# A change to a kernel

A Trainium2 kernel in raw Bass. Each change is traced through the code before it is run; then its result is given, and at the end why.

## The inputs

From the reference program:

~~~python
D_MODEL = 1024
BATCH = 1
SEQ = 512
DEPTH = 1
CTX_LEN = 256
GRID_W = 64
A_HEADS = 8
A_DH = 64
A_DV = 2 * A_DH
A_WIDTH = A_HEADS * A_DV
H_HEADS = 8
H_DK = 128
H_DV = 128
H_WIDTH = H_HEADS * H_DV
CHUNK = 64
Q_BLOCK = 128
ROPE_BASE = 10000.0
EPS = 1e-6
IN_COLS = (
    ("attn_k", A_HEADS * 2 * A_DH),
    ("attn_v", A_WIDTH),
    ("hgrn_i", H_WIDTH),
    ("hgrn_f_fwd", H_HEADS * H_DK),
    ("hgrn_f_bwd", H_HEADS * H_DK),
    ("attn_q", A_HEADS * 2 * A_DH),
    ("hgrn_q", H_HEADS * H_DK),
    ("attn_z", A_WIDTH),
    ("hgrn_z", H_WIDTH),
    ("merge_gate", 2 * D_MODEL),
)
IN_WIDTH = (4 * A_HEADS * A_DH + A_WIDTH + H_WIDTH + 3 * H_HEADS * H_DK
            + A_WIDTH + H_WIDTH + 2 * D_MODEL)
kernel_name = "hybrid_diffattn_hgrn2_dit_layer"
_drawn_inputs = setup_inputs
def setup_inputs(seed: int = 0) -> dict:
    key = jax.random.key(seed)
    ks = jax.random.split(key, 24)
    D = D_MODEL
    def nrm(k, shape, s):
        return jax.random.normal(k, shape, jnp.float32) * s
    return {
        "x": nrm(ks[0], (BATCH, SEQ, D), 1.0),
        "c": nrm(ks[1], (BATCH, D), 1.0),
        "ctx": nrm(ks[2], (BATCH, CTX_LEN, D), 1.0),
        "c_ctx": nrm(ks[3], (D,), 1.0),
        "w_mod": nrm(ks[4], (DEPTH, D, 3 * D), D ** -0.5),
        "b_mod": nrm(ks[5], (DEPTH, 3 * D), 0.02),
        "norm_gain": 1.0 + nrm(ks[6], (DEPTH, D), 0.02),
        "w_in": nrm(ks[7], (DEPTH, D, IN_WIDTH), D ** -0.5),
        "q_norm_gain": 1.0 + nrm(ks[8], (DEPTH, A_DH), 0.02),
        "k_norm_gain": 1.0 + nrm(ks[9], (DEPTH, A_DH), 0.02),
        "lambda_q1": nrm(ks[10], (DEPTH, A_DH), 0.1),
        "lambda_k1": nrm(ks[11], (DEPTH, A_DH), 0.1),
        "lambda_q2": nrm(ks[12], (DEPTH, A_DH), 0.1),
        "lambda_k2": nrm(ks[13], (DEPTH, A_DH), 0.1),
        "subln_gain": 1.0 + nrm(ks[14], (DEPTH, A_DV), 0.02),
        "hgrn_lb_fwd": nrm(ks[15], (DEPTH + 1, H_HEADS * H_DK), 0.5),
        "hgrn_lb_bwd": nrm(ks[16], (DEPTH + 1, H_HEADS * H_DK), 0.5),
        "hgrn_norm_gain": 1.0 + nrm(ks[17], (DEPTH, H_DV), 0.02),
        "w_br_attn": nrm(ks[18], (DEPTH, A_WIDTH, D), A_WIDTH ** -0.5),
        "w_br_hgrn": nrm(ks[19], (DEPTH, H_WIDTH, D), H_WIDTH ** -0.5),
        "w_out": nrm(ks[20], (DEPTH, D, D), D ** -0.5),
    }
def setup_inputs(seed=0):
    import zlib
    import numpy as np
    out = dict(_drawn_inputs(seed))
    spreads = {}
    factors = {'b_mod': 3.099,
     'norm_gain': 7.153,
     'q_norm_gain': 8.0,
     'k_norm_gain': 8.0,
     'lambda_q1': 8.0,
     'lambda_q2': 4.428,
     'subln_gain': 8.0,
     'hgrn_lb_fwd': 8.0,
     'hgrn_lb_bwd': 8.0,
     'hgrn_norm_gain': 8.0}
    for name, (base, spread) in spreads.items():
        noise = np.random.default_rng([zlib.crc32(name.encode()), seed]).standard_normal(out[name].shape)
        drawn = base * np.exp(spread * noise) if base else spread * noise
        out[name] = jnp.asarray(drawn.astype(out[name].dtype))
    for name, factor in factors.items():
        out[name] = (out[name] * factor).astype(out[name].dtype)
    return out
~~~

## The kernel

This version passes the check below. Parts that the changes do not touch are left out, as marked.

~~~python
from contextlib import ExitStack
import concourse.bass as bass
from concourse import mybir
F32 = mybir.dt.float32
F32R = mybir.dt.float32r
I32 = mybir.dt.int32
ALU = mybir.AluOpType
ACT = mybir.ActivationFunctionType
AX = mybir.AxisListType
P = 128
D = 1024
KB = D // P
TC = 256
TL = 512
T = TC + TL
HEADS = 8
PAIRS = HEADS // 2
DH = 64
CH = 128
LEVELS = 7
NCH = TL // CH
UC = 256
# ... lines 23 to 25 left out
COL = {"attn_k": 0, "attn_v": 1024, "hgrn_i": 2048, "hgrn_f": 3072, "hgrn_b": 4096, "attn_q": 5120,
       "hgrn_q": 6144, "attn_z": 7168, "hgrn_z": 8192, "gate_a": 9216, "gate_h": 10240}
LAT = slice(TC, T)
CTX = slice(0, TC)
A_UNIT = 4 * PAIRS + 4
M_UNIT = A_UNIT + 4 * PAIRS + 4
O_UNIT = M_UNIT + 12
N_UNIT = O_UNIT + 4
MOD_UNITS = 8
GATE_UNITS = 4
# ... lines 36 to 51 left out
M_ORDER = ["gh0", "gh1", "ba0", "bh0", "gh2", "ba1", "bh1", "gh3", "ba2", "bh2", "ba3", "bh3"]
GATE_BLOCK = 2 * len(M_ORDER)
OUT_BLOCK = GATE_BLOCK + 2
class Chain:
    def __init__(self, eng, sem):
        self.eng, self.sem, self.n = eng, sem, 0
# ... lines 58 to 61 left out
def hybrid_layer(nc, a, out):
    with ExitStack() as ctx:
        block = None
        def sem(name):
            return ctx.enter_context(nc.semaphore(name))
        base = (nc.sbuf_base + 63) // 64 * 64
        at = [base]
        def place(name, shape, dt=F32, offset=None):
            size = 1
            for d in shape[1:]:
                size *= d
            size *= 4
            if offset is None:
                offset = at[0]
                at[0] += (size + 31) // 32 * 32
            return nc.alloc_sbuf_tensor_at(name, shape, dt, offset=offset)
        hTh = place("hTh", [P, KB, T], F32R)
        hTl = place("hTl", [P, KB, T], F32R)
        wraw = [place(f"wraw{i}", [P, KB, UC]) for i in range(2)]
        wh = [place(f"wh{i}", [P, KB, UC], F32R) for i in range(2)]
        wl = [place(f"wl{i}", [P, KB, UC], F32R) for i in range(2)]
        ident = place("ident", [P, P])
        gate = place("gate", [P, D])
        mhalf = place("mhalf", [P, 16])
        scT = place("scT", [P, KB, 2])
        bmT = place("bmT", [P, 16])
# ... lines 88 to 90 left out
        lb = place("lb", [P, 2, HEADS])
        om = place("om", [P, 2, HEADS])
        nom = place("nom", [P, 2, HEADS])
# ... lines 94 to 101 left out
        nmax = place("nmax", [P, 8, 2])
        esum = place("esum", [P, 8, 2])
        coef = place("coef", [P, 8, 2])
        ssA = place("ssA", [P, 8])
        eA = place("eA", [P, 8])
        rrA = place("rrA", [P, 8])
        ssn = place("ssn", [P, 8])
        rrn = place("rrn", [P, 8])
# ... lines 110 to 115 stand in the diff
        o = R + K16
        qs = place("qs", [P, 2, TL], offset=o)
        sig = place("sig", [P, 2, 2, T], offset=o + 4096)
        zh = place("zh", [P, HEADS, TL], offset=o)
        o += K16
        K_ = place("K_", [P, 2, 2, T], offset=o); o += 12288
        Q_ = place("Q_", [P, 2, 2, TL], offset=o); o += 8192
        totE = place("totE", [P, 2, 2, T], offset=o); o += 12288
# ... lines 124 to 129 left out
        masks = place("masks", [P, LEVELS + 1, CH], I32, offset=R + 6 * K16)
        oTA = place("oTA", [P, HEADS, TL], offset=R + K16)
        zA = place("zA", [P, HEADS, TL], offset=R + 2 * K16)
        ga = place("ga", [P, KB, TL], offset=R + 3 * K16)
        o2 = R + 3 * K16
        qn = place("qn", [P, 10, UC], offset=o2); o2 += 10240
# ... lines 136 to 141 left out
        VA = place("VA", [P, 6, UC], offset=o2); o2 += 6144
        qT = place("qT", [P, 2, TL], offset=o2); o2 += 4096
        kT = place("kT", [P, 2, T], offset=o2); o2 += 6144
        E_ = place("E_", [P, 2, T], offset=o2); o2 += 6144
        W_ = place("W_", [P, T], offset=o2); o2 += 3072
        WT = place("WT", [P, T], offset=o2); o2 += 3072
        on = place("on", [P, P], offset=o2); o2 += 512
        junk = place("junk", [P, P], offset=o2); o2 += 512
# ... lines 150 to 159 left out
        ytmp = place("ytmp", [P, 2, 2, UC], offset=R + 6 * K16)
        PB = [ctx.enter_context(nc.psum_tensor(f"PB{i}", [P, 512], F32)) for i in range(2)]
        PX = ctx.enter_context(nc.psum_tensor("PX", [P, 6, 512], F32))
# ... lines 163 to 171 stand in the diff
        hi_ready = sem("hi_ready")
        lo_ready = sem("lo_ready")
        mod_used = sem("mod_used")
        gate_used = sem("gate_used")
        blk_ready = [sem(f"blk_ready{i}") for i in range(2)]
        blk_free = [sem(f"blk_free{i}") for i in range(2)]
        dve_chain = sem("dve_chain")
        act_chain = sem("act_chain")
# ... lines 180 to 188 left out
        xT_used = sem("xT_used")
        h_split = sem("h_split")
# ... lines 191 to 223 left out
        t1_ready = sem("t1_ready")
        qn_ready = sem("qn_ready")
# ... lines 226 to 231 stand in the diff
        wT_ready = sem("wT_ready")
        wT_copied = sem("wT_copied")
# ... lines 234 to 236 left out
        onA_ready = sem("onA_ready")
        oTA_ready = sem("oTA_ready")
        oTA_done = sem("oTA_done")
# ... lines 240 to 250 left out
        w_in = a["w_in"][0]
        w_mod = a["w_mod"][0]
        def unit_source(n):
            def cols(m, c0):
                return m[:, c0:c0 + UC].rearrange("(k p) c -> p k c", p=P)
# ... lines 256 to 260 left out
            if n < M_UNIT:
                n -= A_UNIT
# ... lines 263 to 269 stand in the diff
                    return cols(w_in, COL["gate_h"] + UC * j)
                return cols(a["w_br_attn"][0] if kind == "ba" else a["w_br_hgrn"][0], UC * j)
            return cols(a["w_out"][0], UC * (n - O_UNIT))
# ... lines 273 to 290 stand in the diff
                        if u < 2:
                            sp.wait_ge(lo_ready, O_UNIT - 1 + u)
                        else:
                            sp.wait_ge(gate_used, u - 1)
                        c0 = 2 * D + u * UC
# ... lines 296 to 302 stand in the diff
                    sp.wait_ge(lo_ready, n - 1)
                sp.dma_start(wraw[n % 2][:], unit_source(n)).then_inc(raw_ready[n % 2], 16)
            sp.wait_ge(m_ready, 8)
            sp.dma_start(xb[:], a["x"][0].rearrange("(t p) d -> p t d", p=P)).then_inc(xb_in, 16)
            ov = out[0].rearrange("(t p) d -> p t d", p=P)
            for n in range(8):
                sp.wait_ge(o_ready, n + 1)
# ... lines 310 to 314 left out
        def _(pe):
# ... lines 316 to 319 left out
            def feature_block(dst, s, cb, cols, ks=range(KB), yh=hTh, yl=hTl):
                c = slice(cb * P, cb * P + P)
                for k in ks:
                    last = mm3(dst, wh[s][:, k, c], wl[s][:, k, c], yh[:, k, cols], yl[:, k, cols],
                               k == 0, k == KB - 1)
                return last
# ... lines 326 to 331 left out
            def open_block(b, n):
                if not (isinstance(n, int) and n == 0):
# ... lines 334 to 347 stand in the diff
                if g >= 2:
                    pe.wait_ge(xT_used, g - 1)
# ... lines 350 to 353 left out
            def h_proj(p, s):
                b, n = hblock(p, s)
                j = -1 if s < 3 else (s - 3) // 3
# ... lines 357 to 364 stand in the diff
                        last = token_tile(PB[b][:, i * UC:(i + 1) * UC], ws, 2 * s + i)
                elif s in (5, 8):
                    for cb in range(2):
                        last = feature_block(PB[b][:, cb * UC:(cb + 1) * UC], ws, cb, CTX)
                else:
                    cb = (s - 3) % 3 if s < 9 else s - 9
                    last = feature_block(PB[b][:, :], ws, cb, LAT)
                last.then_inc(blk_ready[b], 1)
# ... lines 373 to 422 left out
            def h_core(c, s):
# ... lines 424 to 433 left out
                else:
                    h_kv(c, 2)
# ... lines 436 to 443 stand in the diff
                    h_proj(p, s)
                    if s == 0 and p > 1:
# ... lines 446 to 448 left out
            for s in range(11):
                if s < 3:
                    h_proj(PAIRS, s)
                else:
                    b, n = hblock(PAIRS, s)
                    u, cb = divmod(s - 3, 2)
                    if cb == 0:
                        pe.wait_ge(lo_ready, 4 * PAIRS + u + 1)
                    open_block(b, n)
                    feature_block(PB[b][:, :], u % 2, cb, LAT).then_inc(blk_ready[b], 1)
                if s == 0:
                    h_outT(PAIRS - 2, 0)
                    h_outT(PAIRS - 2, 1)
# ... lines 462 to 477 stand in the diff
            def ga_proj(s, ks):
                b, n = ablock(PAIRS, s)
                u, cb = divmod(s - 3, 2)
                if ks == 0:
                    if cb == 0:
                        pe.wait_ge(lo_ready, A_UNIT + 4 * PAIRS + u + 1)
# ... lines 484 to 487 left out
            def a_qkT(c, h):
# ... lines 489 to 493 left out
                        pe.wait_ge(oT_done, 2 * PAIRS)
                        pe.wait_ge(kv_used, 4 * PAIRS)
# ... lines 496 to 504 stand in the diff
                h, qt = divmod(j, 4)
                if j == 0:
# ... lines 507 to 522 stand in the diff
            def a_pv(c, j):
# ... lines 524 to 536 stand in the diff
                    proj(1)
# ... lines 538 to 554 stand in the diff
                if s == 4:
                    h_outT(PAIRS - 1, 0)
# ... lines 557 to 560 left out
            for s in range(10):
                if s < 3:
                    a_slot(PAIRS - 1, s, lambda ks: a_proj(PAIRS, s, ks))
# ... lines 564 to 569 stand in the diff
                pe.wait_ge(lo_ready, n + 1)
                for cb in range(2):
                    b, cnt = mblock(2 * i + cb)
# ... lines 573 to 575 left out
                    else:
                        ready, yh, yl = (yA_ready, yAh, yAl) if what[:2] == "ba" else (yH_ready, yHh, yHl)
                        for k in range(KB):
                            pe.wait_ge(ready, k + 1)
                            last = feature_block(PB[b][:, :], n % 2, cb, slice(0, TL), [k], yh, yl)
                    last.then_inc(blk_ready[b], 1)
# ... lines 582 to 588 stand in the diff
                    last = nc.tensor.matmul(PB[b][:, (u % 2) * UC:(u % 2 + 1) * UC], scb[:, k, :],
                                            wraw[u % 2][:, k, :], start=(k == 0), stop=(k == KB - 1))
                last.then_inc(gate_used, 1)
            pe.wait_ge(m_ready, 8)
            for i in range(4):
                pe.wait_ge(lo_ready, O_UNIT + i + 1)
                for half in range(2):
                    b, cnt = mblock(OUT_BLOCK + 2 * i + half)
# ... lines 597 to 600 left out
                    last.then_inc(blk_ready[b], 1)
        @block.scalar
# ... lines 603 to 623 stand in the diff
                link(f(sqx[:], xt[:, t, :], ACT.Square, accum_out=ssx[:, t:t + 1]))
            act.sem_inc(ssx_ready, 1)
            act.wait_ge(lbd_ready, 1)
# ... lines 627 to 632 stand in the diff
                n = TC if c else TL
                act.wait_ge(xT_ready, g + 1)
                if g >= 2:
# ... lines 636 to 643 stand in the diff
                if s < 3:
# ... lines 645 to 647 left out
                    f(V[:, 2 * s:2 * s + 2, :], PB[b][:, :].rearrange("p (t c) -> p t c", t=2),
                      ACT.Copy).then_inc(v_ready, 1)
                    act.wait_ge(v_ready, 3 * c + s + 1)
                    act.sem_inc(blk_free[b], 1)
# ... lines 652 to 680 left out
            def h_square(c, h):
# ... lines 682 to 684 left out
                for ch in range(NCH):
                    last = f(mixQ[:, h, ch * P:ch * P + P], LV[h][:, ch * P:ch * P + P], ACT.Square,
                             accum_out=ssH[:, h, ch:ch + 1])
# ... lines 688 to 704 left out
            HI_AT = {2: 1, 5: 2, 8: 3, 10: 4}
# ... lines 706 to 712 stand in the diff
                hi_after(0, 0, s, {5: 2, 8: 3, 10: 4})
# ... lines 714 to 748 left out
            f(lame[:], lame[:], ACT.Exp).then_inc(lame_ready, 1)
            def a_evac(p, s):
                b, n = ablock(p, s)
                act.wait_ge(blk_ready[b], n + 1)
                if s < 3:
                    if not (isinstance(p, int) and p == 1):
                        act.wait_ge(pv_ready, 8 * (p - 1))
                    f(VA[:, 2 * s:2 * s + 2, :], PB[b][:, :].rearrange("p (t c) -> p t c", t=2),
# ... lines 757 to 766 stand in the diff
                        act.wait_ge(tab_ready, 1)
                    f(rtmp[:, 0, :], PB[b][:, :], ACT.Copy)
                    link(f(rtmp[:, 1, :], PB[b][:, :], ACT.Square))
                    act.sem_inc(blk_free[b], 1)
# ... lines 771 to 786 stand in the diff
                f(WT[:], WB[:, 0:768], ACT.Copy).then_inc(wT_copied, 1)
            def a_exp(c, j):
                for m in range(2):
# ... lines 790 to 803 stand in the diff
                if s >= 2:
# ... lines 805 to 814 stand in the diff
                        a_evac(p, s)
# ... lines 816 to 824 stand in the diff
                act.wait_ge(blk_ready[b], n + 1)
                f(ga[:, s - 3, :], PB[b][:, :], ACT.Copy).then_inc(ga_ready, 1)
                act.wait_ge(ga_ready, s - 2)
                act.sem_inc(blk_free[b], 1)
            for s in range(10):
# ... lines 830 to 832 left out
                if 0 < s < 3:
# ... lines 834 to 850 stand in the diff
            f(ga[:], ga[:], ACT.Sigmoid).then_inc(gasig_ready, 1)
            act.wait_ge(onA_ready, 8 * PAIRS)
            act.wait_ge(oTA_done, 8 * PAIRS)
            for k in range(KB):
                f(ysig[:, k, :], zA[:, k, :], ACT.Sigmoid).then_inc(ysig_ready, 1)
            for i, what in enumerate(M_ORDER):
                if what[:2] == "gh":
# ... lines 858 to 860 left out
                    for cb in range(2):
                        b, cnt = mblock(2 * i + cb)
# ... lines 863 to 865 left out
                        act.sem_inc(blk_free[b], 1)
                if i + 2 < len(M_ORDER):
                    m_hi(i + 2)
            for i in range(4):
                if i < 2:
                    b, c0 = mblock(2 * (10 + i) + 1)
                    act.wait_ge(blk_ready[b], c0 + 1)
                else:
# ... lines 874 to 880 stand in the diff
            link = Chain(dve, dve_chain)
            v = nc.vector
            def bc(ap, shape):
# ... lines 884 to 889 stand in the diff
            dve.wait_ge(rrx_ready, 1)
            for t in range(6):
                v.tensor_scalar(xt[:, t, :], xt[:, t, :], rrx[:, t:t + 1], None, ALU.mult).then_inc(xn_ready, 1)
            dve.wait_ge(mod_used, MOD_UNITS)
# ... lines 894 to 898 left out
            for g in range(2 * KB):
                k, c = divmod(g, 2)
                n = TC if c else TL
                cols = CTX if c else LAT
                dve.wait_ge(xT_used, g + 1)
                link(v.tensor_copy(hTh[:, k, cols], htmp[:, g % 2, 0:n]))
                v.tensor_tensor(hTl[:, k, cols], htmp[:, g % 2, 0:n], hTh[:, k, cols].bitcast(F32),
                                ALU.subtract).then_inc(h_split, 1)
            def halves(ap, l, which):
                return ap.rearrange("p (n two b) -> p n two b", two=2, b=1 << l)[:, :, which, :]
            def h_qmul(p, i):
                b, n = hblock(p, 9 + i)
                dve.wait_ge(qsig_ready, 2 * p + i + 1)
# ... lines 912 to 925 stand in the diff
                    link(v.tensor_tensor(mixK[:, h, :], K_[:, h, 0, LAT], K_[:, h, 1, LAT], ALU.add))
# ... lines 927 to 973 left out
            def h_slot(c, s):
# ... lines 975 to 983 left out
                elif s == 10:
                    h_states(c, 2)
# ... lines 986 to 1001 stand in the diff
                if s >= 3:
                    b, n = hblock(PAIRS, s)
                    dve.wait_ge(zsig_ready, s - 2)
                    v.tensor_tensor(zh[:, s - 3, :], PB[b][:, :], zh[:, s - 3, :], ALU.mult).then_inc(zh_ready, 1)
                    dve.wait_ge(zh_ready, s - 2)
                    dve.sem_inc(blk_free[b], 1)
            h_norm(PAIRS - 1, 0)
            h_norm(PAIRS - 1, 1)
# ... lines 1010 to 1016 stand in the diff
                v.tensor_tensor(cosg[:, i, :, :], cosg[:, i, :, :], bc(g, [P, 4, DH]), ALU.mult)
                for x_ in range(2):
                    for h in range(2):
                        lo = 32 * x_ + 16 * h
                        src = 32 * x_ + 16 * (1 - h)
# ... lines 1022 to 1024 left out
            v.tensor_reduce(lame[:], rtmp_lam[:, 0:4:2, :], AX.X, ALU.add).then_inc(lamd_ready, 1)
            dve.wait_ge(lame_ready, 1)
            link(v.tensor_tensor(lamv[:], lame[:, 1:2], lame[:, 0:1], ALU.subtract))
# ... lines 1028 to 1046 stand in the diff
                    v.tensor_tensor(dst.rearrange("p t (g d) -> p (t g) d", d=DH), g3(rtmp[:, 2, :]),
                                    bc(gqk[:, 1:2, :], [P, 8, DH]), ALU.mult).then_inc(qn_ready, 1)
                    return
                v.tensor_tensor(g3(rtmp[:, 2, :]), g3(rtmp[:, 0, :]), bc(rrn[:].unsqueeze(2), [P, 8, DH]),
                                ALU.mult).then_inc(u_ready, 1)
# ... lines 1052 to 1060 left out
                dve.wait_ge(t1_ready, i + 1)
                v.tensor_tensor(dst, rtmp[:, 3, :].rearrange("p (t c) -> p t c", t=2),
                                rtmp[:, 1, :].rearrange("p (t c) -> p t c", t=2), ALU.add).then_inc(qn_ready, 1)
# ... lines 1064 to 1070 stand in the diff
                link(v.reciprocal(coef[:, j, 0:1], esum[:, j, 1:2]))
                link(v.tensor_tensor(coef[:, j, 1:2], coef[:, j, 0:1], esum[:, j, 0:1], ALU.mult))
                link(v.tensor_scalar(coef[:, j, 0:1], coef[:, j, 1:2], lamv[:, 0:1], None, ALU.mult))
# ... lines 1074 to 1076 left out
                v.scalar_tensor_tensor(W_[:], E_[:, 1, :], coef[:, j, 0:1], E_[:, 0, :],
                                       ALU.mult, ALU.add).then_inc(w_ready, 1)
            def a_norm(c, j):
# ... lines 1080 to 1100 stand in the diff
            a_norm(PAIRS - 1, 7)
            dve.wait_ge(oTA_ready, 8 * PAIRS)
            dve.wait_ge(oTA_done, 8 * PAIRS)
# ... lines 1104 to 1157 left out
        def _(pool):
# ... lines 1159 to 1187 left out
            def a_rsqrt(c, j):
                pool.wait_ge(sqA_ready, 8 * c + j + 1)
                link(g.tensor_scalar(rrA[:, j:j + 1], ssA[:, j:j + 1], 1.0 / P, None, ALU.mult))
# ... lines 1191 to 1228 stand in the diff
            a_rsqrt(PAIRS - 1, 7)
            for n in range(M_UNIT + 1, N_UNIT):
# ... lines 1231 to 1234 left out
def shape_constants():
    import numpy as np
    i = np.arange(CH)
    masks = np.zeros((CH, LEVELS + 1, CH), np.int32)
# ... lines 1239 to 1266 left out
~~~

## The check

Each version is built for the chip and then run in the instruction-level simulator with its race detector on. The run must end, and the outputs must be finite and agree with the reference within bounds. A version can fail by a data race, a semaphore race, a deadlock, NaN or inf, wrong values, a read of memory that it has not written, or a refusal by the build. The simulator fills memory that was never written with NaN and refuses most reads of bytes that still belong to an earlier tile.

## Change 1, to the kernel above

~~~diff
--- before.py
+++ after.py
@@ -110,6 +110,8 @@
         R = (at[0] + 63) // 64 * 64
         K16 = 16384
         oTH = place("oTH", [P, HEADS, TL], offset=R)
+        wmod = [place(f"wmod{u}", [P, KB, UC], offset=R + k * 8192) for u, k in
+                enumerate((0, 1, 5, 7, 8, 9, 10, 11))]
         xt = place("xt", [P, 6, D], offset=R + K16)
         htmp = place("htmp", [P, 2, TL], offset=R + 3 * K16)
         sqx = place("sqx", [P, D], offset=R + 3 * K16 + 4096)
@@ -163,9 +165,12 @@
         LV = [PX[:, i, :] for i in range(2)]
         X = [PX[:, 2:4, :].rearrange("p a b -> p (a b)"),
              PX[:, 4:6, :].rearrange("p a b -> p (a b)")]
-        SB = PX[:, 0:4, :]
-        WB = PX[:, 4:6, :].rearrange("p a b -> p (a b)")
+        SB = PX[:, 0:3, :].rearrange("p a b -> p (a b)")
+        WB = PX[:, 3:5, :].rearrange("p a b -> p (a b)")
+        OB = PX[:, 5, :]
         const_in = sem("const_in")
+        c_in = sem("c_in")
+        mod_in = [sem(f"mod_in{u}") for u in range(MOD_UNITS)]
         x_in = sem("x_in")
         xb_in = sem("xb_in")
         raw_ready = [sem(f"raw_ready{i}") for i in range(2)]
@@ -226,6 +231,7 @@
         qkT_ready = sem("qkT_ready")
         qkT_copied = sem("qkT_copied")
         s_ready = sem("s_ready")
+        s_shared = sem("s_shared")
         max_ready = sem("max_ready")
         exp_ready = sem("exp_ready")
         w_ready = sem("w_ready")
@@ -263,7 +269,7 @@
                 p, j = divmod(n, 4)
                 if n >= 4 * PAIRS:
                     return cols(w_in, COL["gate_a"] + UC * (n - 4 * PAIRS))
-                return cols(w_in, COL[("attn_z", "attn_q", "attn_k", "attn_v")[j]] + UC * p)
+                return cols(w_in, COL[("attn_q", "attn_k", "attn_z", "attn_v")[j]] + UC * p)
             if n < O_UNIT:
                 kind, j = M_ORDER[n - M_UNIT][:2], int(M_ORDER[n - M_UNIT][2])
                 if kind == "gh":
@@ -273,18 +279,11 @@
         block = ctx.enter_context(nc.Block())
         @block.sync
         def _(sp):
-            small = [(ident[:], a["ident"]), (masks[:], a["masks"]),
-                     (scT[:, :, 0], a["c"][0].rearrange("(k p) -> p k", p=P)),
-                     (scT[:, :, 1], a["c_ctx"].rearrange("(k p) -> p k", p=P))]
-            for dst, src in small:
-                sp.dma_start(dst, src, allow_slow_non_contiguous=True).then_inc(const_in, 16)
             sp.dma_start(xt[:, 0:2, :], a["ctx"][0].rearrange("(t p) d -> p t d", p=P)).then_inc(x_in, 16)
             sp.dma_start(xt[:, 2:6, :], a["x"][0].rearrange("(t p) d -> p t d", p=P)).then_inc(x_in, 16)
             for u in range(MOD_UNITS):
-                if u >= 2:
-                    sp.wait_ge(mod_used, u - 1)
-                sp.dma_start(wraw[u % 2][:], w_mod[:, u * UC:(u + 1) * UC].rearrange("(k p) c -> p k c", p=P)
-                             ).then_inc(raw_ready[u % 2], 16)
+                sp.dma_start(wmod[u][:], w_mod[:, u * UC:(u + 1) * UC].rearrange("(k p) c -> p k c", p=P)
+                             ).then_inc(mod_in[u], 16)
             for n in range(N_UNIT):
                 if n == O_UNIT:
                     for u in range(GATE_UNITS):
@@ -296,7 +295,7 @@
                         sp.dma_start(wraw[u % 2][:], w_mod[:, c0:c0 + UC].rearrange("(k p) c -> p k c", p=P)
                                      ).then_inc(raw_ready[u % 2], 16)
                 if n < 2:
-                    sp.wait_ge(mod_used, MOD_UNITS - 1 + n)
+                    pass
                 elif O_UNIT <= n < O_UNIT + 2:
                     sp.wait_ge(gate_used, GATE_UNITS - 1 + n - O_UNIT)
                 else:
@@ -334,14 +333,14 @@
                     pe.wait_ge(blk_free[b], n)
             pe.wait_ge(sc_ready, 1)
             for u in range(MOD_UNITS):
-                pe.wait_ge(raw_ready[u % 2], 16 * (u // 2 + 1))
+                pe.wait_ge(mod_in[u], 16)
                 for cb in range(2):
                     j = 2 * u + cb
                     for k in range(KB):
-                        last = nc.tensor.matmul(X[0][:, 2 * j:2 * j + 2], wraw[u % 2][:, k, cb * P:cb * P + P],
+                        last = nc.tensor.matmul(X[0][:, 2 * j:2 * j + 2], wmod[u][:, k, cb * P:cb * P + P],
                                                 scT[:, k, :], start=(k == 0), stop=(k == KB - 1))
                 last.then_inc(mod_used, 1)
-            pe.wait_ge(const_in, 16 * 4)
+            pe.wait_ge(const_in, 16 * 11)
             pe.wait_ge(xn_ready, 6)
             for g in range(2 * KB):
                 k, c = divmod(g, 2)
@@ -357,8 +356,6 @@
                 ws, _, wn = unit(0, p, j)
                 if s in (0, 3, 6, 9):
                     pe.wait_ge(lo_ready, wn + 1)
-                if isinstance(p, int) and p == 0 and s < 5:
-                    pe.wait_ge(xT_used, 2 * KB)
                 open_block(b, n)
                 if s < 3:
                     for i in range(2):
@@ -436,8 +433,14 @@
                     h_kv(c, 3)
                     h_out(c, 0)
                     h_out(c, 1)
+            pe.wait_ge(lo_ready, 1)
+            pe.wait_ge(xT_used, 2 * KB)
+            for k in range(KB):
+                pe.wait_ge(h_split, 2 * k + 1)
+                last = feature_block(PB[1][:, :], 0, 0, LAT, [k])
+            last.then_inc(blk_ready[1], 1)
             pe.wait_ge(h_split, 2 * KB)
-            for s in range(3, 11):
+            for s in range(4, 11):
                 h_proj(0, s)
             for p in range(1, PAIRS):
                 for s in range(11):
@@ -462,16 +465,16 @@
                 h_core(PAIRS - 1, s)
             def a_proj(p, s, ks):
                 b, n = ablock(p, s)
-                j = -1 if s < 3 else 0 if s < 5 else 1 if s < 7 else 2
+                j = -1 if s < 3 else 0 if s < 5 else 1 if s < 8 else 2
                 ws, _, wn = unit(A_UNIT, p, j)
                 if ks == 0:
-                    if s in (0, 3, 5, 7):
+                    if s in (0, 3, 5, 8):
                         pe.wait_ge(lo_ready, wn + 1)
                     open_block(b, n)
-                if 3 <= s < 5:
-                    last = feature_block(PB[b][:, :], ws, s - 3, LAT, range(4 * ks, 4 * ks + 4))
+                if s >= 8:
+                    last = feature_block(PB[b][:, :], ws, s - 8, LAT, range(4 * ks, 4 * ks + 4))
                 else:
-                    t = (2 * s if s < 3 else 2 + 2 * (s - 5) if s < 7 else 2 * (s - 7)) + ks
+                    t = (2 * s if s < 3 else 2 + 2 * (s - 3) if s < 5 else 2 * (s - 5)) + ks
                     last = token_tile(PB[b][:, ks * UC:(ks + 1) * UC], ws, t)
                 if ks == 1:
                     last.then_inc(blk_ready[b], 1)
@@ -496,9 +499,9 @@
                 else:
                     pe.wait_ge(qkT_copied, 2 * c + 1)
                 for i in range(4):
-                    nc.tensor.transpose(SB[:, 0, i * P:i * P + P], qn[:, i, h * P:h * P + P], ident[:])
+                    nc.tensor.transpose(SB[:, i * P:i * P + P], qn[:, i, h * P:h * P + P], ident[:])
                 for i in range(6):
-                    last = nc.tensor.transpose(SB[:, 1 + i // 4, (i % 4) * P:(i % 4 + 1) * P],
+                    last = nc.tensor.transpose(SB[:, 512 + i * P:512 + (i + 1) * P],
                                                qn[:, 4 + i, h * P:h * P + P], ident[:])
                 last.then_inc(qkT_ready, 1)
             def a_scores(c, j):
@@ -507,16 +510,19 @@
                     pe.wait_ge(qkT_copied, 2 * c + 2)
                 if not (isinstance(c, int) and c == 0 and j == 0):
                     pe.wait_ge(exp_ready, 16 * c + 2 * j)
-                for kh in range(2):
-                    for m in range(2):
-                        r = slice(m * DH, m * DH + DH)
-                        last = nc.tensor.matmul(SB[:, 2 * m + kh, 0:384], qT[r, h, qt * P:qt * P + P],
-                                                kT[r, h, kh * 384:kh * 384 + 384], start=True, stop=True)
+                for m, k0, k1 in ((0, 512, 768), (1, 256, 768), (0, 0, 512), (1, 0, 256)):
+                    if (m, k0) == (1, 0):
+                        pe.wait_ge(s_shared, 8 * c + j + 1)
+                    r = slice(m * DH, m * DH + DH)
+                    last = nc.tensor.matmul(SB[:, m * T + k0:m * T + k1], qT[r, h, qt * P:qt * P + P],
+                                            kT[r, h, k0:k1], start=True, stop=True)
+                    if (m, k0) == (0, 512):
+                        last.then_inc(s_shared, 1)
                 last.then_inc(s_ready, 1)
             def a_wT(c, j):
                 pe.wait_ge(w_ready, 8 * c + j + 1)
                 if not (isinstance(c, int) and c == 0 and j == 0):
-                    pe.wait_ge(oTA_done, 8 * c + j)
+                    pe.wait_ge(wT_copied, 8 * c + j)
                 for i in range(6):
                     last = nc.tensor.transpose(WB[:, i * P:i * P + P], W_[:, i * P:i * P + P], ident[:])
                 last.then_inc(wT_ready, 1)
@@ -524,13 +530,15 @@
                 h = j // 4
                 pe.wait_ge(wT_copied, 8 * c + j + 1)
                 pe.wait_ge(va_ready, 3 * c + 3)
+                if not (isinstance(c, int) and c == 0 and j == 0):
+                    pe.wait_ge(oTA_done, 8 * c + j)
                 for i in range(6):
-                    last = nc.tensor.matmul(WB[:, 768:896], WT[:, i * P:i * P + P], VA[:, i, h * P:h * P + P],
+                    last = nc.tensor.matmul(OB[:, 0:128], WT[:, i * P:i * P + P], VA[:, i, h * P:h * P + P],
                                             start=(i == 0), stop=(i == 5))
                 last.then_inc(pv_ready, 1)
             def a_outT(c, j):
                 pe.wait_ge(onA_ready, 8 * c + j + 1)
-                nc.tensor.transpose(WB[:, 896:1024], on[:], ident[:]).then_inc(oTA_ready, 1)
+                nc.tensor.transpose(OB[:, 128:256], on[:], ident[:]).then_inc(oTA_ready, 1)
             def a_slot(c, s, proj):
                 proj(0)
                 if s == 0:
@@ -538,17 +546,17 @@
                     a_qkT(c, 0)
                     a_qkT(c, 1)
                     return
+                if s == 1 and c > 0:
+                    a_outT(c - 1, 7)
+                if s <= 8:
+                    a_scores(c, s - 1)
                 if s >= 3:
                     a_outT(c, s - 3)
-                if s <= 8:
-                    a_scores(c, s - 1)
                 if s >= 2:
                     a_wT(c, s - 2)
                 proj(1)
                 if s >= 2:
                     a_pv(c, s - 2)
-                if s == 9:
-                    a_outT(c, 7)
             for s in range(3, 10):
                 a_proj(0, s, 0)
                 a_proj(0, s, 1)
@@ -564,6 +572,7 @@
                 else:
                     a_slot(PAIRS - 1, s, lambda ks: ga_proj(s, ks))
             ga_proj(10, 0)
+            a_outT(PAIRS - 1, 7)
             ga_proj(10, 1)
             for i, what in enumerate(M_ORDER):
                 n = M_UNIT + i
@@ -582,7 +591,7 @@
             pe.wait_ge(scb_ready, 1)
             for u in range(GATE_UNITS):
                 b, cnt = mblock(GATE_BLOCK + u // 2)
-                pe.wait_ge(raw_ready[u % 2], 16 * (MOD_UNITS // 2 + O_UNIT // 2 + u // 2 + 1))
+                pe.wait_ge(raw_ready[u % 2], 16 * (O_UNIT // 2 + u // 2 + 1))
                 if u % 2 == 0:
                     open_block(b, cnt)
                 for k in range(KB):
@@ -603,21 +612,22 @@
         def _(act):
             link = Chain(act, act_chain)
             f = nc.scalar.activation
-            def split_hi(n, cnt, extra=0):
-                s = n % 2 if isinstance(n, int) else None
-                act.wait_ge(raw_ready[s], 16 * (MOD_UNITS // 2 + extra + cnt + 1))
-                f(wh[s][:], wraw[s][:], ACT.Copy).then_inc(hi_ready, 1)
-            for dst, src in [(bmT[:], a["b_mod"][0, 0:2 * D].rearrange("(j p) -> p j", p=P)),
+            for i, name in enumerate(("c", "c_ctx")):
+                src = a[name][0] if name == "c" else a[name]
+                act.dma_start(scT[:, :, i], src.rearrange("(k p) -> p k", p=P),
+                              allow_slow_non_contiguous=True).then_inc(c_in, 16)
+            for dst, src in [(ident[:], a["ident"]), (bmT[:], a["b_mod"][0, 0:2 * D].rearrange("(j p) -> p j", p=P)),
                              (ngT[:], a["norm_gain"][0].rearrange("(k p) -> p k", p=P)),
                              (gH[:], a["hgrn_norm_gain"][0].rearrange("(p o) -> p o", o=1)),
                              (gA[:], a["subln_gain"][0].rearrange("(p o) -> p o", o=1)),
-                             (gate[:], a["b_mod"][0:1, 2 * D:3 * D].to_broadcast([P, D]))]:
+                             (gate[:], a["b_mod"][0:1, 2 * D:3 * D].to_broadcast([P, D])),
+                             (masks[:], a["masks"])]:
                 act.dma_start(dst, src, allow_slow_non_contiguous=True).then_inc(const_in, 16)
             for d, name in enumerate(("hgrn_lb_fwd", "hgrn_lb_bwd")):
                 for l in range(2):
                     act.dma_start(lbraw[:, d, l, :], a[name][l].rearrange("(h p) -> p h", p=P),
                                   allow_slow_non_contiguous=True).then_inc(const_in, 16)
-            act.wait_ge(const_in, 16 * 13)
+            act.wait_ge(c_in, 32)
             f(modT[:, 0:KB, :], scT[:], ACT.Sigmoid).then_inc(sig_c, 1)
             act.wait_ge(x_in, 32)
             for t in range(6):
@@ -627,6 +637,9 @@
             f(lb[:], om[:], ACT.Sigmoid).then_inc(lb_ready, 1)
             act.wait_ge(lb_ready, 1)
             f(om[:], om[:], ACT.Sigmoid, scale=-1.0).then_inc(lb_ready, 1)
+            for n in range(2):
+                act.wait_ge(raw_ready[n], 16)
+                f(wh[n][:], wraw[n][:], ACT.Copy).then_inc(hi_ready, 1)
             act.wait_ge(mod_final, 1)
             for g in range(2 * KB):
                 k, c = divmod(g, 2)
@@ -636,8 +649,6 @@
                     act.wait_ge(h_split, g - 1)
                 f(htmp[:, g % 2, 0:n], PB[g % 2][:, 0:n], ACT.Identity, scale=modT[:, KB + k, c:c + 1],
                   bias=modT[:, k, c:c + 1]).then_inc(xT_used, 1)
-                if g in (3, 9):
-                    split_hi(g // 6, 0)
             def h_evac(p, s):
                 b, n = hblock(p, s)
                 act.wait_ge(blk_ready[b], n + 1)
@@ -706,7 +717,7 @@
             def hi_after(base_, p, s, table):
                 if s in table:
                     sl, cnt, n = unit(base_, p, table[s])
-                    act.wait_ge(raw_ready[sl], 16 * (MOD_UNITS // 2 + cnt + 1))
+                    act.wait_ge(raw_ready[sl], 16 * (cnt + 1))
                     f(wh[sl][:], wraw[sl][:], ACT.Copy).then_inc(hi_ready, 1)
             for s in range(3, 11):
                 h_evac(0, s)
@@ -757,10 +768,10 @@
                       ACT.Copy).then_inc(va_ready, 1)
                     act.wait_ge(va_ready, 3 * (p - 1) + s + 1)
                     act.sem_inc(blk_free[b], 1)
-                elif s < 5:
-                    f(zA[:, 2 * p + s - 3, :], PB[b][:, :], ACT.Copy).then_inc(blk_free[b], 1)
+                elif s >= 8:
+                    f(zA[:, 2 * p + s - 8, :], PB[b][:, :], ACT.Copy).then_inc(blk_free[b], 1)
                 else:
-                    i = 5 * p + s - 5
+                    i = 5 * p + s - 3
                     if not (isinstance(i, int) and i == 0):
                         act.wait_ge(qn_ready, i)
                     else:
@@ -771,16 +782,16 @@
                     act.sem_inc(raw_copied, 1)
             def a_qkT_copy(c, h):
                 act.wait_ge(qkT_ready, 2 * c + h + 1)
-                f(qT[:, h, :], SB[:, 0, :], ACT.Copy)
-                f(kT[:, h, :], PX[:, 1:3, :].rearrange("p a b -> p (a b)")[:, 0:T], ACT.Copy).then_inc(qkT_copied, 1)
+                f(qT[:, h, :], SB[:, 0:TL], ACT.Copy)
+                f(kT[:, h, :], SB[:, TL:TL + T], ACT.Copy).then_inc(qkT_copied, 1)
             def a_square(c, j):
                 act.wait_ge(pv_ready, 8 * c + j + 1)
-                link(f(junk[:], WB[:, 768:896], ACT.Square, accum_out=ssA[:, j:j + 1]))
+                link(f(junk[:], OB[:, 0:128], ACT.Square, accum_out=ssA[:, j:j + 1]))
                 act.sem_inc(sqA_ready, 1)
             def a_outT_copy(c, j):
                 h, qt = divmod(j, 4)
                 act.wait_ge(oTA_ready, 8 * c + j + 1)
-                f(oTA[:, 2 * c + h, qt * P:qt * P + P], WB[:, 896:1024], ACT.Copy,
+                f(oTA[:, 2 * c + h, qt * P:qt * P + P], OB[:, 128:256], ACT.Copy,
                   scale=gA[:, 0:1]).then_inc(oTA_done, 1)
             def a_wT_copy(c, j):
                 act.wait_ge(wT_ready, 8 * c + j + 1)
@@ -790,14 +801,18 @@
                     act.wait_ge(max_ready, 16 * c + 2 * j + m + 1)
                     if not (isinstance(c, int) and c == 0 and j == 0):
                         act.wait_ge(w_ready, 8 * c + j)
-                    link(f(E_[:, m, :].rearrange("p (a b) -> p a b", a=2), SB[:, 2 * m:2 * m + 2, 0:384], ACT.Exp,
+                    link(f(E_[:, m, :], SB[:, m * T:(m + 1) * T], ACT.Exp,
                            bias=nmax[:, j, m:m + 1], accum_out=esum[:, j, m:m + 1]))
                     act.sem_inc(exp_ready, 1)
             def a_slot_core(c, s):
                 if s == 0:
+                    if c > 0:
+                        a_square(c - 1, 7)
                     a_qkT_copy(c, 0)
                     a_qkT_copy(c, 1)
                     return
+                if s == 1 and c > 0:
+                    a_outT_copy(c - 1, 7)
                 if s >= 3:
                     a_square(c, s - 3)
                     a_outT_copy(c, s - 3)
@@ -805,10 +820,10 @@
                     a_wT_copy(c, s - 2)
                 if s <= 8:
                     a_exp(c, s - 1)
-            A_HI = {2: 1, 4: 2, 6: 3, 9: 4}
+            A_HI = {2: 1, 4: 2, 7: 3, 9: 4}
             for s in range(3, 10):
                 a_evac(0, s)
-                hi_after(A_UNIT, 0, s, {4: 2, 6: 3, 9: 4})
+                hi_after(A_UNIT, 0, s, {4: 2, 7: 3, 9: 4})
             for p in range(1, PAIRS):
                 for s in range(10):
                     if s == 0:
@@ -816,9 +831,6 @@
                     a_slot_core(p - 1, s)
                     if s > 0:
                         a_evac(p, s)
-                    if s == 9:
-                        a_square(p - 1, 7)
-                        a_outT_copy(p - 1, 7)
                     hi_after(A_UNIT, p, s, A_HI)
             def ga_evac(s):
                 b, n = ablock(PAIRS, s)
@@ -834,17 +846,16 @@
                     a_evac(PAIRS, s)
                 elif s >= 3:
                     ga_evac(s)
-                if s == 9:
-                    a_square(PAIRS - 1, 7)
-                    a_outT_copy(PAIRS - 1, 7)
                 hi_after(A_UNIT, PAIRS, s, {2: 1, 4: 2, 6: 3, 8: 4})
+            a_square(PAIRS - 1, 7)
             ga_evac(10)
+            a_outT_copy(PAIRS - 1, 7)
             def m_hi(i):
                 sl, cnt, n = unit(M_UNIT, 0, i)
                 if i >= 2:
                     b, c0 = mblock(2 * (i - 2) + 1)
                     act.wait_ge(blk_ready[b], c0 + 1)
-                act.wait_ge(raw_ready[sl], 16 * (MOD_UNITS // 2 + cnt + 1))
+                act.wait_ge(raw_ready[sl], 16 * (cnt + 1))
                 f(wh[sl][:], wraw[sl][:], ACT.Copy).then_inc(hi_ready, 1)
             m_hi(1)
             act.wait_ge(ga_ready, 8)
@@ -874,7 +885,7 @@
                     b, c0 = mblock(OUT_BLOCK + 2 * (i - 2) + 1)
                     act.wait_ge(blk_ready[b], c0)
                 sl, cnt, n = unit(O_UNIT, 0, i)
-                act.wait_ge(raw_ready[sl], 16 * (MOD_UNITS // 2 + GATE_UNITS // 2 + cnt + 1))
+                act.wait_ge(raw_ready[sl], 16 * (GATE_UNITS // 2 + cnt + 1))
                 f(wh[sl][:], wraw[sl][:], ACT.Copy).then_inc(hi_ready, 1)
         @block.vector
         def _(dve):
@@ -884,6 +895,7 @@
                 return ap.to_broadcast(shape)
             dve.wait_ge(sig_c, 1)
             v.tensor_tensor(scT[:], scT[:], modT[:, 0:KB, :], ALU.mult).then_inc(sc_ready, 1)
+            dve.wait_ge(const_in, 16 * 11)
             v.tensor_tensor(om[:], lbraw[:, :, 0, :], lbraw[:, :, 1, :], ALU.subtract).then_inc(lbd_ready, 1)
             dve.wait_ge(lb_ready, 2)
             link(v.tensor_scalar(nom[:], om[:], -1.0, None, ALU.mult))
@@ -912,14 +924,13 @@
                 v.tensor_tensor(qs[:, i, :], PB[b][:, :], qs[:, i, :], ALU.mult).then_inc(q_ready, 1)
                 dve.wait_ge(q_ready, 2 * p + i + 1)
                 dve.sem_inc(blk_free[b], 1)
-            def h_prep_gates(p):
-                for h in range(2):
-                    for d in range(2):
-                        head = 2 * p + h
-                        v.tensor_scalar(totE[:, h, d, :], sig[:, h, d, :], om[:, d, head:head + 1],
-                                        lb[:, d, head:head + 1], ALU.mult, ALU.add)
-                        link(v.tensor_scalar(K_[:, h, d, :], sig[:, h, d, :], nom[:, d, head:head + 1],
-                                             om[:, d, head:head + 1], ALU.mult, ALU.add))
+            def h_prep_gates(p, h):
+                for d in range(2):
+                    head = 2 * p + h
+                    v.tensor_scalar(totE[:, h, d, :], sig[:, h, d, :], om[:, d, head:head + 1],
+                                    lb[:, d, head:head + 1], ALU.mult, ALU.add)
+                    link(v.tensor_scalar(K_[:, h, d, :], sig[:, h, d, :], nom[:, d, head:head + 1],
+                                         om[:, d, head:head + 1], ALU.mult, ALU.add))
             def h_prep_queries(p):
                 for h in range(2):
                     v.tensor_copy(mixQ[:, h, :], qs[:, h, :])
@@ -986,16 +997,18 @@
                     h_states(c, 3)
             h_qmul(0, 0)
             h_qmul(0, 1)
-            h_prep_gates(0)
+            h_prep_gates(0, 0)
+            h_prep_gates(0, 1)
             h_prep_queries(0)
             for p in range(1, PAIRS):
                 for s in range(11):
                     h_slot(p - 1, s)
                     if s >= 9:
                         h_qmul(p, s - 9)
-                h_prep_gates(p)
+                h_prep_gates(p, 0)
                 h_norm(p - 1, 0)
                 h_norm(p - 1, 1)
+                h_prep_gates(p, 1)
                 h_prep_queries(p)
             for s in range(11):
                 h_slot(PAIRS - 1, s)
@@ -1010,7 +1023,7 @@
             for head in range(HEADS):
                 dve.wait_ge(oT_done, head + 1)
                 v.tensor_tensor(oTH[:, head, :], oTH[:, head, :], zh[:, head, :], ALU.mult).then_inc(oTH_final, 1)
-            dve.wait_ge(const_in, 16 * 23)
+            dve.wait_ge(const_in, 16 * 21)
             link(v.tensor_scalar(gqk[:, 0, :], gqk[:, 0, :], DH ** -0.5, None, ALU.mult))
             for i in range(2):
                 g = gqk[:, i:i + 1, :]
@@ -1028,19 +1041,19 @@
             link(v.tensor_scalar(lamv[:], lamv[:], -LAM_INIT, None, ALU.add))
             v.tensor_scalar(gA[:], gA[:], 1.0 - LAM_INIT, None, ALU.mult).then_inc(tab_ready, 1)
             def a_rope(p, s):
-                i = 5 * p + s - 5
+                i = 5 * p + s - 3
                 dve.wait_ge(raw_copied, i + 1)
                 link_ss = v.tensor_reduce(ssn[:], rtmp[:, 1, :].rearrange("p (g d) -> p g d", d=DH), AX.X, ALU.add)
                 link_ss.then_inc(ssn_ready, 1)
                 dve.wait_ge(rrn_ready, i + 1)
                 g3 = lambda ap: ap.rearrange("p (g d) -> p g d", d=DH)
-                which = 0 if s < 7 else 1
-                first = 2 * (s - 5) if s < 7 else 4 + 2 * (s - 7)
-                lat = 2 * (s - 5) if s < 7 else 2 * (s - 8)
-                if s == 5 and not (isinstance(p, int) and p == 0):
+                which = 0 if s < 5 else 1
+                first = 2 * (s - 3) if s < 5 else 4 + 2 * (s - 5)
+                lat = 2 * (s - 3) if s < 5 else 2 * (s - 6)
+                if s == 3 and not (isinstance(p, int) and p == 0):
                     dve.wait_ge(qkT_ready, 2 * p)
                 dst = qn[:, first:first + 2, :]
-                if s == 7:
+                if s == 5:
                     link(v.tensor_tensor(g3(rtmp[:, 2, :]), g3(rtmp[:, 0, :]), bc(rrn[:].unsqueeze(2), [P, 8, DH]),
                                          ALU.mult))
                     dve.sem_inc(u_ready, 1)
@@ -1064,7 +1077,7 @@
             def a_max(c, j):
                 dve.wait_ge(s_ready, 8 * c + j + 1)
                 for m in range(2):
-                    v.tensor_reduce(nmax[:, j, m:m + 1], SB[:, 2 * m:2 * m + 2, 0:384], AX.XY, ALU.max,
+                    v.tensor_reduce(nmax[:, j, m:m + 1], SB[:, m * T:(m + 1) * T], AX.X, ALU.max,
                                     negate=True).then_inc(max_ready, 1)
             def a_weights(c, j):
                 dve.wait_ge(exp_ready, 16 * c + 2 * j + 2)
@@ -1080,21 +1093,21 @@
                 dve.wait_ge(rrA_ready, 8 * c + j + 1)
                 if not (isinstance(c, int) and c == 0 and j == 0):
                     dve.wait_ge(oTA_ready, 8 * c + j)
-                v.tensor_scalar(on[:], WB[:, 768:896], rrA[:, j:j + 1], None, ALU.mult).then_inc(onA_ready, 1)
+                v.tensor_scalar(on[:], OB[:, 0:128], rrA[:, j:j + 1], None, ALU.mult).then_inc(onA_ready, 1)
             def a_slot(c, s):
+                if s == 0 and c > 0:
+                    a_norm(c - 1, 7)
                 if s >= 3:
                     a_norm(c, s - 3)
                 if 1 <= s <= 8:
                     a_max(c, s - 1)
                     a_weights(c, s - 1)
-            for s in range(5, 10):
+            for s in range(3, 8):
                 a_rope(0, s)
             for p in range(1, PAIRS):
                 for s in range(10):
                     a_slot(p - 1, s)
-                    if s == 9:
-                        a_norm(p - 1, 7)
-                    if s >= 5:
+                    if 3 <= s < 8:
                         a_rope(p, s)
             for s in range(10):
                 a_slot(PAIRS - 1, s)
@@ -1191,38 +1204,40 @@
                 link(g.tensor_tensor(rrA[:, j:j + 1], rrA[:, j:j + 1], eA[:, j:j + 1], ALU.add))
                 g.tensor_tensor(rrA[:, j:j + 1], rrA[:, j:j + 1], mhalf[:, 0:1], ALU.pow).then_inc(rrA_ready, 1)
             def a_rope(p, s):
-                i = 5 * p + s - 5
+                i = 5 * p + s - 3
                 pool.wait_ge(ssn_ready, i + 1)
                 rsqrt(rrn[:], ssn[:], 1.0 / DH, EPS, rrn_ready)
                 pool.wait_ge(u_ready, i + 1)
-                which = 0 if s < 7 else 1
-                lat = 2 * (s - 5) if s < 7 else 2 * (s - 8)
-                if s == 7:
+                which = 0 if s < 5 else 1
+                lat = 2 * (s - 3) if s < 5 else 2 * (s - 6)
+                if s == 5:
                     return pool.sem_inc(t1_ready, 1)
                 for t in range(2):
                     last = g.tensor_tensor(rtmp[:, 3, t * UC:(t + 1) * UC].rearrange("p (g d) -> p g d", d=DH),
                                            rtmp[:, 2, t * UC:(t + 1) * UC].rearrange("p (g d) -> p g d", d=DH),
                                            cosg[:, which, lat + t:lat + t + 1, :].to_broadcast([P, 4, DH]), ALU.mult)
                 last.then_inc(t1_ready, 1)
-            A_LO = {2: 1, 4: 2, 6: 3, 9: 4}
+            A_LO = {2: 1, 4: 2, 7: 3, 9: 4}
             def lo_after(p, s, table):
                 if s in table:
                     sl, _, n = unit(A_UNIT, p, table[s])
                     split_lo(sl, n)
             for s in range(3, 10):
-                if s >= 5:
+                if s < 8:
                     a_rope(0, s)
-                lo_after(0, s, {4: 2, 6: 3, 9: 4})
+                lo_after(0, s, {4: 2, 7: 3, 9: 4})
             for p in range(1, PAIRS):
                 for s in range(10):
+                    if s == 0 and p > 1:
+                        a_rsqrt(p - 2, 7)
                     if s >= 3:
                         a_rsqrt(p - 1, s - 3)
-                    if s == 9:
-                        a_rsqrt(p - 1, 7)
-                    if s >= 5:
+                    if 3 <= s < 8:
                         a_rope(p, s)
                     lo_after(p, s, A_LO)
             for s in range(10):
+                if s == 0:
+                    a_rsqrt(PAIRS - 2, 7)
                 if s >= 3:
                     a_rsqrt(PAIRS - 1, s - 3)
                 lo_after(PAIRS, s, {2: 1, 4: 2, 6: 3, 8: 4})
~~~

### Trace

1. Hunks in order.
- `wmod[0..7]`: eight SBUF tiles of 8192 B at R + k·8192, k = 0,1,5,7,8,9,10,11.
- PSUM: SB = PX banks 0-2 flat, WB = banks 3-4, OB = bank 5. New semaphores `c_in`, `mod_in[u]`, `s_shared`.
- Attention unit order becomes q, k, z, v.
- SP: the four small DMAs leave, mod weights go to `wmod`, the `mod_used` waits go.
- PE: reads `wmod`, waits `const_in` 176, block (0,3) is peeled with per-k `h_split` waits.
- PE attention: new `a_proj` slots, flat SB transposes, four score matmuls with `s_shared`, `a_wT` waits `wT_copied`, `a_pv` waits `oTA_done`, `a_outT` is moved.
- ACT: `c_in` DMAs, ident and masks DMAs, first two hi-splits earlier, `raw_ready` counts lose MOD_UNITS//2, the j=7 tail moves.
- DVE: `const_in` waits 176 and 336, `h_prep_gates` split per head, rope slots 3..7, `a_norm(c-1,7)` at s=0.
- Pool: rope slots, `A_LO`, `a_rsqrt(p-2,7)` at s=0.

2. Does `wmod` overlap live tiles? Offsets from R: wmod0,1 cover 0..16384, which is `oTH`. `xt` covers 16384..40960. wmod2 covers 40960..49152. `htmp` and `sqx` cover 49152..57344. wmod3..7 cover 57344..98304, and `masks` starts at 98304. No tile of the opening phase is hit. Later writers of those bytes (`sig`, `K_`, `totE`, `oTH` among them) follow `blk_ready`, which PE raises after its mod matmuls, and matmuls complete in program order. Each `wmod[u]` is written by its own DMA and read after `mod_in[u]` reaches 16.

3. `raw_ready` counts. Unit n is now the first user of `wraw`, so slot n%2 reaches 16·(cnt+1). Gate unit u needs 16·(O_UNIT//2 + u//2 + 1): O_UNIT = 52, so 26 earlier loads per slot, and u=0 waits 432. This matches. Units 0 and 1 need no wait, since nothing read `wraw` before.

4. `const_in` counts. ACT issues 7 + 4 = 11 DMAs, giving 176. Before the change the total was 4 + 9 = 13 and the late wait was 23, so ten more increments come from lines left out; 11 + 10 = 21 agrees with `16 * 21`. When those ten are issued is not printed. ACT drops its own wait `const_in, 16*13`. DVE gains the wait before reading `lbraw`, and `bmT`, `ngT` are read later on DVE or behind `mod_final`. `scT` is covered by `c_in` 32, the full count of two DMAs. Any Pool wait on `const_in` is in lines left out.

5. The peeled block. PE waits `lo_ready` 1 and `xT_used` 16, so ACT has finished reading PB[1]. For k the LAT group is g = 2k, and `h_split` ≥ 2k+1 covers `hTh[:,k,LAT]` and `hTl[:,k,LAT]`. k=0 waits 1, k=7 waits 15; DVE reaches these without PE. The removed `xT_used` wait for s<5 is covered by the earlier wait on the same queue. `hblock` is left out, so the identity of PB[1] with block (0,3) cannot be checked.

6. Score matmuls and banks. m=0 uses rows 0-63, m=1 rows 64-127, two row tiles. Columns: (0,512,768) → 512..768, bank 1; (1,256,768) → 1024..1536, bank 2; (0,0,512) → bank 0; (1,0,256) → 768..1024, bank 1. None crosses a bank. The Trainium skill, "PSUM — Partial Sum Buffer", forbids two row tiles in one bank at once. The fourth waits `s_shared` ≥ 8c+j+1, raised by the first on completion: values 1, then 14 at c=1, j=5, then 32. A second `start=True` in bank 1 clears bits, not data, and nothing accumulates there. For j ≥ 1 the previous readers are covered by `exp_ready` ≥ 16c+2j, and for j=0 by `qkT_copied` ≥ 2c+2.

7. Readers of SB. DVE `a_max` reads m=0 as columns 0..768 (banks 0 and 1), then m=1 as columns 768..1536 (banks 1 and 2). ACT `a_exp` for m=0 waits `max_ready` ≥ 16c+2j+1 and `w_ready` ≥ 8c+j, then reads columns 0..768.

8. Can ACT's m=0 exp run while DVE's m=1 reduce runs? At c=0, j=0: DVE raises `max_ready` to 1 after the first reduce and starts the second on bank 1 columns 768..1024 and bank 2. ACT passes `max_ready` ≥ 1 and reads banks 0 and 1, all 128 partitions. `w_ready` ≥ 8c+j belongs to the previous j and is already met. No wait ties the exp to `max_ready` = 2. The old layout gave m=0 banks 0-1 and m=1 banks 2-3, so these two reads never shared a bank. The Trainium skill, "PSUM — Partial Sum Buffer", states that ScalarE and VectorE on one bank and quadrant collide, reads against reads and disjoint columns included. The two accesses to bank 1 are unordered on every j, first at c=0, j=0. Lines 788-789 and the `a_exp` body are printed whole, so no hidden wait closes this.

9. WB. `a_wT(c,j)` waits `wT_copied` ≥ 8c+j, so ACT has read the previous WB. ACT's overwrite of `WT`: `wT_ready` j+1 comes from a transpose issued after `a_pv(j-1)` on PE, in program order. Closed.

10. OB, bank 5. Sequence per j: `a_pv` writes, ACT squares after `pv_ready`, Pool after `sqA_ready`, DVE `a_norm` after `rrA_ready`, PE `a_outT` after `onA_ready`, ACT copy after `oTA_ready`, next `a_pv` after `oTA_done` ≥ 8c+j. Each user waits on the one before, so the bank has one engine at a time.

11. Deadlock in the moved tail? For c=1, s=0: ACT `a_square(0,7)` needs `pv_ready` 8, raised at the previous s=9. Pool runs `a_rsqrt(0,7)` at p=2, s=0. DVE `a_norm(0,7)` needs `oTA_ready` 7 from `a_outT(0,6)`. PE `a_outT(0,7)` at s=1 needs `onA_ready` 8, then ACT copies at s=1 and `a_pv(1,0)` at s=2 gets `oTA_done` 8. In slot s ≥ 3, PE issues scores(s-1) first, needing `exp_ready` from the previous slot. ACT's copy of s-3 then waits for `a_outT(s-3)`, which needs DVE's `a_norm`, placed before `a_max`. No cycle. The final tail runs square, rsqrt, norm, `a_outT`, copy in the same order.

12. Rope indices. s=3,4 give q tiles t = 2,4 (+ks), qn 0..3; s=5 gives context k tiles 0,1, qn 4,5; s=6,7 give t = 2,4, qn 6..9 and lat 0,2. i = 5p+s-3 runs 0..19 on ACT, DVE and Pool alike. The hi and lo tables place unit 3 after s=7, when slot reuse by the k unit has ended. `qkT_ready` ≥ 2p guards the first `qn` overwrite at s=3.

13. `a_qkT` writes SB 0..1280; h=1 waits `qkT_copied`, and the h=0 waits are left out. `h_prep_gates(p,1)` only moves later on DVE, still before `h_prep_queries`.

14. Weighing. Counts, layouts and the moved tail close. One fault remains: ACT's m=0 exp and DVE's m=1 max both read PX bank 1 with nothing ordering them, on every query tile. The forecast is a PSUM bank conflict, met at the first attention slot.

Verdict before the run: it fails with a data race (chance of passing: 25 in 100).

### Result

The version failed with a data race.

~~~text
PsumBankConflict: PSUM bank conflict (core 0): Activation READ(PX) and the earlier DVE READ(PX) both use PSUM bank 3, partitions 0-31, and nothing orders them: the earlier instruction is DVE instruction #669 and engine Activation is only synchronized with DVE instructions through #668.
Prior Instruction I-9898 : DVE TensorReduce out=[dt.float32@nmax_76_set+1:[[16, 128], [1, 1]]] in=[dt.float32@PX_set+768:[[3072, 128], [1, 768]]] op=AluOpType.max axis=AxisListType.X negate=True  update:S[max_ready]++1
Current Instruction I-7908 : ACT Activation wait:S[max_ready]>=1 out=[dt.float32@E__121_set:[[1536, 128], [1, 768]], dt.float32@esum_77_set:[[16, 128], [1, 1]]] in=[dt.float32@PX_set:[[3072, 128], [1, 768]], dt.float32@nmax_76_set:[[16, 128], [1, 1]], 1, 0] func=ActivationFunctionType.Exp  update:S[act_chain]++1
~~~

## Trying a fix

Step 8 found this fault. Bank 3 of the message is PX bank 1, as PB fills two banks first: DVE #669 reads `PX_set+768` for m=1, while ACT I-7908, waiting only `max_ready` >= 1, reads from column 0. ACT must wait for both maxima.

~~~diff
--- before.py
+++ after.py
@@ -799,5 +799,5 @@
             def a_exp(c, j):
                 for m in range(2):
-                    act.wait_ge(max_ready, 16 * c + 2 * j + m + 1)
+                    act.wait_ge(max_ready, 16 * c + 2 * j + 2)
                     if not (isinstance(c, int) and c == 0 and j == 0):
                         act.wait_ge(w_ready, 8 * c + j)
~~~

Both exponentials of a query tile now start after both DVE maxima, and the next scores already wait for both exponentials, so bank sharing is ordered throughout. The second maximum needs only `s_ready`, so no cycle arises, and the count 16c+2j+2 is reached before `a_weights` waits. The remaining risk is a second fault hidden behind the first, chiefly at the left-out waits of `a_qkT` and `a_weights` or in the moved tail. Chance of passing: 84 in 100.

The patched version passed the check.

The pass confirms that ordering the m=0 exp behind both maxima closes this fault in the simulator; the patched version was not run on a chip. It cures the fault with just the order needed, gives up the overlap of the m=0 exp with the m=1 maximum, and keeps the whole change. Giving each m its own banks would also mend it, but needs a fourth bank, which `WB` now holds. The forecast's remaining risk named left-out waits and the moved tail, and the run showed a fault in neither.

## Why change 1 failed

The deciding rule comes from the Trainium skill, "PSUM — Partial Sum Buffer": ScalarE and VectorE must not be on one bank and quadrant together, reads against reads and disjoint columns included. The same wait was safe before the change because `SB[:, 2 * m:2 * m + 2, 0:384]` gave each m two banks of its own. By that page a chip would be harmed when the reads overlap: a collision error and wrong read data (not run).

The trace in hindsight. Steps 7 and 8 decided it, and both hold. Two details are loose: step 13 says that the h=0 waits of `a_qkT` are left out, though two of them are printed, and step 2 lists `sig`, which at R + 20480..32768 lies on `xt` and on no `wmod` tile.

Step 2 rested on left-out lines for the tiles placed after `totE`, which may lie on `wmod` tiles, and for their writers, step 4 for the ten later `const_in` increments and any Pool wait, step 5 on `hblock`, step 12 on the left-out `unit`, and step 13 on the h=0 waits of `a_qkT`, of which only those on `oT_done` and `kv_used` are printed. The patched version keeps all of these unchanged and passes, so the simulator's check found no fault in them; the chip is not run. The trace named no second fault, and the run showed none.

To carry over. When a change repacks a PSUM tile so that sub-ranges come to share a bank, recompute the banks of every reader and writer, and check that the per-range waits still keep two different engines from accessing one bank and quadrant at the same time, reads against reads included.
